# A change to a kernel

A Trainium2 kernel in raw Bass. Each change is traced through the code before it is run; then its result is given, and at the end why.

## The inputs

From the reference program:

~~~python
D_MODEL = 1024
BATCH = 1
SEQ = 512
DEPTH = 2
MLA_HEADS = 4
QK_NOPE_DIM = 128
QK_ROPE_DIM = 64
QK_HEAD_DIM = QK_NOPE_DIM + QK_ROPE_DIM
V_HEAD_DIM = 128
Q_LORA_RANK = 256
KV_LORA_RANK = 128
ROPE_THETA = 10000.0
SB_HEADS = 4
SB_HEAD_DIM = 128
D_FF = 2816
CONV_WIDTH = 3
BLOCK_Q = 128
SUB = 16
N_SUB = BLOCK_Q // SUB
EPS = 1e-6
N_MOD = 6
MLA_WIDTH = MLA_HEADS * V_HEAD_DIM
SB_WIDTH = SB_HEADS * SB_HEAD_DIM
IN_SPLITS = (Q_LORA_RANK, KV_LORA_RANK, QK_ROPE_DIM, SB_WIDTH, SB_WIDTH, SB_WIDTH, D_MODEL, D_MODEL)
D_IN = sum(IN_SPLITS)
IN_SPLIT_POINTS = [sum(IN_SPLITS[:i + 1]) for i in range(len(IN_SPLITS) - 1)]
CTX_LEN = 256
GRID_W = 64
N_MIXERS = 2
N_HEADS = 16
N_KV_HEADS = 4
HEAD_DIM = D_MODEL // N_HEADS
KV_GROUP = N_HEADS // N_KV_HEADS
ROPE_PAIRS_PER_AXIS = HEAD_DIM // 4
Q_BLOCK = 128
CONV_WIDTH_2 = 31
CONV_PAD = CONV_WIDTH_2 // 2
D_FF_2 = (((8 * D_MODEL + 2) // 3 + 255) // 256) * 256
N_CONV_LAYERS = (DEPTH + N_MIXERS - 1) // N_MIXERS
def setup_inputs(seed=0):
    out = dict(first_inputs(seed))
    for name, value in second_inputs(seed + 1).items():
        if name != "x":
            out[name + "_2"] = value
    return out
def setup_inputs(seed=0):
    import zlib
    import numpy as np
    out = dict(_drawn_inputs(seed))
    spreads = {}
    factors = {'g_norm1': 8.0,
     'b_in': 6.863,
     'g_q_lat': 8.0,
     'g_kv_lat': 8.0,
     'g_q_head': 8.0,
     'g_k_head': 8.0,
     'g_norm2': 6.708,
     'b_conv': 6.88,
     'conv_b_pw1_2': 64.0,
     'conv_b_dw_2': 200.0,
     'conv_ln_g_2': 23.632,
     'conv_ln_b_2': 64.0,
     'conv_b_pw2_2': 64.0,
     'attn_q_g_2': 64.0,
     'attn_k_g_2': 64.0,
     'ctx_2': 4.085,
     'c_ctx_2': 4.177,
     'b_mod_2': 8.0,
     'norm_g_2': 6.834,
     'conv_w_pw1_2': 2.775,
     'conv_w_dw_2': 2.767,
     'attn_wq_2': 2.731,
     'attn_wk_2': 2.722}
    for name, (base, spread) in spreads.items():
        noise = np.random.default_rng([zlib.crc32(name.encode()), seed]).standard_normal(out[name].shape)
        drawn = base * np.exp(spread * noise) if base else spread * noise
        out[name] = __import__('jax').numpy.asarray(drawn.astype(out[name].dtype))
    for name, factor in factors.items():
        out[name] = (out[name] * factor).astype(out[name].dtype)
    return out
~~~

## The kernel

This version passes the check below. Parts that the changes do not touch are left out, as marked.

~~~python
import math
import numpy as np
import concourse.bass as bass
from concourse import mybir
ALU = mybir.AluOpType
ACT = mybir.ActivationFunctionType
AX = mybir.AxisListType
F32 = mybir.dt.float32
F32R = mybir.dt.float32r
I32 = mybir.dt.int32
P = 128
EPS = 1e-6
# ... lines 13 to 20 left out
        self.at = {}
# ... lines 22 to 27 left out
    def mark(self, name, *event, by=1):
        self.raised[name] = self.raised.get(name, 0) + by
        assert (name, event) not in self.at, (name, event)
        self.at[name, event] = self.raised[name]
        return self.sems[name], by
    def ready(self, name, *event):
        if self.known is None:
            return self.sems[name], self.at.get((name, event), 1)
        return self.sems[name], self.known[name, event]
def constants(theta, rope_half, seq, grid_w, pairs):
    i = np.arange(P)
    cols, at = [], {}
    def put(name, a):
        at[name] = (sum(c.shape[1] for c in cols), a.shape[1])
# ... lines 42 to 62 left out
def write(nc, a, out, tally):
    mark, ready = tally.mark, tally.ready
    _, SEQ, D = a["x"].shape
    CTX = a["ctx_2"].shape[1]
    DEPTH = a["w_in"].shape[0]
    KD = D // P
    QL = a["g_q_lat"].shape[1] // P
    HEADS, NOPE, ROPE = 4, 128, 64
    FF = a["w_down"].shape[1]
    FC = FF // P
    FH = FC // 2
    PARTS = ((0, 6), (6, FH))
    QT = SEQ // P
    KVH, HD = 4, 64
    G_HEADS = a["attn_wq_2"].shape[2] // HD
    TAPS = a["conv_w_dw_2"].shape[1]
    QUADS = 4
# ... lines 80 to 130 left out
    def const(name, lo=0, n=None):
        c, w = CST[name]
        return cst[:, c + lo:c + (w if n is None else lo + n)]
    KB = 1024
    small = sb("small", [48])
    tap_cols = sb("tap_cols", [4, QUADS, KD])
# ... lines 137 to 139 left out
    X = sb("X", [KD, SEQ])
# ... lines 141 to 147 left out
    SV, SY, ST, SR = (sb(n, [SEQ]) for n in ("stat_v", "stat_y", "stat_t", "stat_r"))
# ... lines 149 to 157 left out
    MOD_COLS = 4 * 512
    mod_w = nc.alloc_sbuf_tensor_at("mod_w", [P, MOD_COLS], F32, offset=int(kc_base))
    mod_row = nc.alloc_sbuf_tensor_at("mod_row", [P, 512], F32, offset=int(kc_base + 4 * MOD_COLS))
# ... lines 161 to 163 left out
    def at(name, kb, shape, dt=F32):
        size = int(np.prod(shape)) * 4
        assert kb * KB + size <= 80 * KB, name
        return nc.alloc_sbuf_tensor_at(name, [P, *shape], dt, offset=int(base + kb * KB))
# ... lines 168 to 210 left out
    TMP = {**{("one", i): x for i, x in enumerate(TB)}, **{("both", i): x for i, x in enumerate(JT)}}
# ... lines 212 to 217 left out
    DIAG = at("DIAG", 49, [DIAGONALS, P])
    UQ_LAST = nc.alloc_sbuf_tensor_at("UQ_last", [P, 4, UQ_W], F32, offset=int(hl_base - 4 * KD * SEQ))
    CV_SUM = nc.alloc_sbuf_tensor_at("CV_sum", [P, SPAN], F32, offset=int(tmp_base - 12 * SEQ * 2))
# ... lines 221 to 227 stand in the diff
    v_parts = at("v_parts", 56, [KT, KVH, 3, HD], F32R)
    heads_in = [at(f"heads_in{i}", 74 + 2 * i, [SEQ]) for i in range(3)] + [spare]
    p2 = [nc.alloc_sbuf_tensor_at(f"p2{i}", [P, SEQ + CTX], F32, offset=int(hl_base + 8 * KB + 3 * KB * i)) for i in range(2)]
    p2 += [at(f"p2{i}", 74 + 3 * (i - 2), [SEQ + CTX]) for i in (2, 3)]
    y2_out = nc.alloc_sbuf_tensor_at("y2_out", [P, SEQ], F32, offset=int(tmp_base + 3 * KB))
    p2.append(nc.alloc_sbuf_tensor_at("p24", [P, SEQ + CTX], F32, offset=int(tmp_base)))
    rs2 = [small[:, 32 + i:33 + i] for i in range(5)]
# ... lines 235 to 242 left out
    nm = [small[:, 8 + i:9 + i] for i in range(3)]
    rs = [small[:, 16 + i:17 + i] for i in range(3)]
    ri = [small[:, 24 + i:25 + i] for i in range(3)]
    PS = nc.alloc_psum_tensor("PS", [P, 8, 512], F32)
    TOKENS = {"x": tuple(small[:, QT * i:QT * (i + 1)] for i in range(4)),
              "c": tuple(small[:, 16 + 2 * i:18 + 2 * i] for i in range(4))}
    HEAD_TOKENS = tuple(small[:, 2 * QT * i:2 * QT * (i + 1)] for i in range(4))
    pieces = [], []
    for row, n, src, dup in vec_rows:
        while n:
            k = min(n, P - row % P)
            o = stage[row % P:row % P + k, row // P, :]
# ... lines 255 to 261 left out
    for n in (["bank_full%d" % b for b in range(8)] + ["bank_free%d" % b for b in range(8)]
              + ["raw_in%d" % r for r in range(RAW)]
              + ["w0_in%d" % i for i in range(KD)] + SIGNALS):
        tally.sems[n] = nc.alloc_semaphore(n)
    bank_of, use_of, uses = tally.banks, {}, {}
    holder, turn_of = {}, {"work": 0}
    slabs, split_no, release = [], {}, {}
    def full(job):
        return ready("bank_full%d" % bank_of[job], *job)
    def free(job):
        return tally.sems["bank_free%d" % bank_of[job]], use_of[job]
    def fill(job):
        return mark("bank_full%d" % bank_of[job], *job)
    def empty(job):
        return tally.sems["bank_free%d" % bank_of[job]], 1
    def bank(job, n=SEQ):
        if n > SEQ:
            return banks2(job, n)
        return PS[:, bank_of[job], 0:n]
    def banks2(job, n):
        b = bank_of[job]
        return PS[:, b:b + 2, :].rearrange("p b n -> p (b n)")[:, 0:n]
# ... lines 284 to 291 stand in the diff
        if not isinstance(tag, tuple):
            return "x"
        return tag[1][-1] if tag[0] == "post" else "c" if tag[-1] == "c" else "x"
# ... lines 295 to 298 left out
    def head_in(job):
        return heads_in[attention_jobs.index(job) % len(heads_in)]
# ... lines 301 to 317 left out
    def _(pe):
        def begin(job, ring="work"):
            if ring in ("work", "pair"):
                size = 2 if ring == "pair" else 1
                b = turn_of["work"]
                b += b % size
                b %= 6
                turn_of["work"] = (b + size) % 6
            else:
                b, size = {"stat": 6, "mod": 7}[ring], 1
            begin_at(job, b, size)
        def begin_at(job, b, size):
            bank_of[job] = b
            use_of[job] = uses[b] = uses.get(b, 0) + 1
            for x in range(b, b + size):
                if holder.get(x):
                    pe.wait_ge(*free(holder[x]))
                holder[x] = job
# ... lines 336 to 349 left out
        def gemm(job, w, xh, xl, n, cols=slice(0, P), start=True, stop=True, each=None):
# ... lines 351 to 364 left out
        def both(job, w, i, cols, x, c, first, last, streams="xc"):
# ... lines 366 to 370 left out
        def linear_both(job, src, c_tag, kind="split"):
# ... lines 372 to 442 left out
        def stat(job, parts, n, matrix="ones", ring=None):
            for ev, lo, hi, first, final in parts:
# ... lines 445 to 449 left out
                mm = pe.matmul(bank(job, n), const(matrix)[lo:hi, :], SQ[i][lo:hi, 0:n], start=first, stop=final,
                               skip_group_check=True)
# ... lines 452 to 509 left out
        def start_mods(*blocks, every=2):
            before = None
            for of in blocks:
                if before in MOD_ACC and of not in MOD_ACC:
                    finish(before)
                    before = None
# ... lines 516 to 521 left out
                before = of
# ... lines 523 to 529 left out
        def mod_total(block_of):
# ... lines 531 to 533 left out
            for j in range(4):
                mm = pe.matmul(PS[32 * j:32 * j + 1, bank_of[job], :], const("ones", 0, 1),
                               MOD_ACC[block_of][:, 512 * j:512 * (j + 1)], start=True, stop=True,
                               skip_group_check=True)
# ... lines 538 to 653 left out
        def down(name, w_src, half, n, stat_tag, after=None):
# ... lines 655 to 682 left out
        def conv_both():
# ... lines 684 to 694 left out
            def other_chunks():
                pe.wait_ge(*ready("chunks_added"))
                for s, ring in (("x", "stat"), ("c", "mod")):
                    begin(("mean", s), ring)
                    pe.matmul(bank(("mean", s), NS[s]), const("ones"), CV_SUM[:, at_s[s]], start=True, stop=False,
                              skip_group_check=True)
            quad_taps(KD - 1, other_chunks)
            pe.wait_ge(*free(("taps", KD - 1)))
            for s in ("x", "c"):
                pe.matmul(bank(("mean", s), NS[s]), const("ones"), CV[:, KD - 1, at_s[s]], start=False, stop=True,
                          skip_group_check=True).then_inc(*fill(("mean", s)))
# ... lines 706 to 717 left out
        def quad_taps(j, between=None):
# ... lines 719 to 722 left out
            if last:
                pe.wait_ge(*free(("pw1a", "x", j)))
                pe.wait_ge(*ready("diagonals"))
                for i in range(DIAGONALS):
                    lag = own_to(j) + i
                    for at_s, o in parts:
                        pe.matmul(o, DIAG[:, i, :], U[j % 2][:, at_s.start + lag:at_s.stop + lag], start=i == 0, stop=False,
                                  skip_group_check=True)
# ... lines 731 to 733 left out
            else:
                pe.wait_ge(*ready("shifted", j, 3, 3))
            pe.wait_ge(*ready("tap_weights", j))
            for at_s, o in parts:
                for q in range(QUADS):
                    lag = 4 * q
                    for g in range(4):
                        mm = pe.matmul(o[32 * g:32 * g + 32, :], WQ[j % 2][:, q, g, :],
                                       (UQ_LAST if last else UQ)[:, g, at_s.start + lag:at_s.stop + lag],
                                       start=q == 0 and not last, stop=q == QUADS - 1, skip_group_check=True)
# ... lines 744 to 747 left out
        def attention_inputs():
            tag, c_tag = ("n", 1, "x"), ("n", 1, "c")
            wk = lambda p: a["attn_wk_2"][0, :, p * P:(p + 1) * P]
# ... lines 751 to 757 stand in the diff
                        linear_both(job, a["attn_wv_2"][0, :, g * P:(g + 1) * P], c_tag)
                    else:
# ... lines 760 to 785 stand in the diff
            job, sums, ev = ("swap2", name, g), ("ss", *one), one
            begin(sums, "stat")
            pe.wait_ge(*ready("squares", ev))
            sq = SQ[len(tally.squares) % 2]
            tally.squares.append(ev)
            tally.square_free[ev] = lambda: full(sums)
            for t in range(QT):
# ... lines 793 to 799 stand in the diff
            stat(("ss", "k2", "c", g), [(("k2", "c", g), 0, P, True, True)], CTX, "blocks")
        def values_turned(job, n):
            begin(("turned", *job))
            pe.wait_ge(*free(("v2", "x", job[-1]) if job[0] == "v2" else job))
            for t in range(n // P):
                c = slice(t * P, (t + 1) * P)
                src = (vt[job[-1] % 2] if job[0] == "v" else head_in(job) if job[1] == "x" else vt_c[job[-1]])
                mm = pe.transpose(bank(("turned", *job))[:, c], src[:, c], const("ident"))
            mm.then_inc(*fill(("turned", *job)))
# ... lines 809 to 855 left out
        def stick_scores(l, h):
            for job, kbs in zip([("z", l, h, i) for i in range(3)], ((0,), (1, 3), (2,))):
# ... lines 858 to 860 left out
                for kb in kbs:
# ... lines 862 to 864 left out
                    mm = pe.matmul(o, k_sb[:, h, kb * P:(kb + 1) * P], q_sb[:, h, kb * P:], start=True, stop=True,
                                   skip_group_check=True)
# ... lines 867 to 884 left out
        def swap_halves(l, side, buf):
            for c in range(2):
# ... lines 887 to 889 left out
                pe.matmul(bank(job), const("swap_half"), buf[:, c, :], start=True, stop=True).then_inc(*fill(job))
        def stick_breaking(l):
# ... lines 892 to 903 left out
            def y(h):
# ... lines 905 to 909 left out
                for kb in range(QT):
                    mm = pe.matmul(bank(job)[:, kb * P:SEQ], v_sb[:, kb, h * P:(h + 1) * P],
                                   tl[h % 2][:, off[kb]:off[kb] + SEQ - kb * P], start=kb == 0, stop=kb == QT - 1,
                                   skip_group_check=True)
# ... lines 914 to 926 left out
        def mla(l):
            tiles = [(h, i) for h in range(HEADS) for i in range(QT)]
            def scores(h, i):
# ... lines 930 to 935 left out
                pe.matmul(bank(job, n), qr[half:half + ROPE, h // 2, tile], kr[half:half + ROPE, h // 2, 0:n],
                          start=False, stop=True, skip_group_check=True).then_inc(*fill(job))
# ... lines 938 to 995 left out
        def gqa_attend():
            tiles = [(h, i) for h in range(G_HEADS) for i in range(QT)]
            def scores(n, h, i):
# ... lines 999 to 1002 left out
                if h % 2 == 0 and i == 0:
                    pe.wait_ge(*ready("low_parts", ("q2", "x", h // 2)))
                q, b = q_parts[:, h, i * P:(i + 1) * P], bank_of[job]
                for k in (k_hi, k_lo):
                    pe.matmul(PS[:, b, :], q, k[:, g, 0:SEQ], start=k is k_hi, stop=k is k_lo, skip_group_check=True)
                    mm = pe.matmul(PS[:, b + 1, 0:CTX], q, k[:, g, SEQ:], start=k is k_hi, stop=k is k_lo,
                                   skip_group_check=True)
# ... lines 1010 to 1025 left out
            def pv(u):
                h, half = u // 2, u % 2
                job, g = ("y2", h), h * KVH // G_HEADS
                if half == 0:
                    begin(job, "mod")
                pe.wait_ge(*free(("pt2", h, 2 * half + 1)))
                pe.wait_ge(*free(("pt2_ctx", u)))
                o = bank(job)[:, half * 2 * P:(half + 1) * 2 * P]
                for kb in range(KT):
                    v = v_parts[:, kb, g, h % 2:h % 2 + 2, :].rearrange("p b d -> p (b d)")
                    pe.matmul(o, v, pt2_hi[u % 2][:, kb, :], start=kb == 0, stop=False, skip_group_check=True)
                    mm = pe.matmul(o, v, pt2_lo[u % 2][:, kb, :], start=False, stop=kb == KT - 1, skip_group_check=True)
                mm.then_inc(*(fill(job) if half == 1 else mark("pt2_used", u)))
# ... lines 1039 to 1044 stand in the diff
                    turn(n - 4, *tiles[n - 4])
            for j in range(KD):
                job = ("wo2", j)
                begin(job)
# ... lines 1049 to 1131 left out
    def _(dve):
# ... lines 1133 to 1398 left out
        def ffn_both():
            norms_to_h("f", 0)
            for lo, hi in F_GROUPS:
                for f in range(lo, hi):
# ... lines 1403 to 1408 left out
                    dve.tensor_tensor(o[:, 0:BOTH], SL[f % 2][:, :], bank(u3, BOTH), ALU.mult).then_inc(*empty(u3))
                    dve.wait_ge(*ready("g_high", "both", f))
                    low_of(gb_l[:, f - lo, :], gb_h[:, f - lo, :], i, BOTH, "g_low", "both", f)
                for j in range(KD):
# ... lines 1413 to 1418 left out
                    if lo > 0:
                        dve.wait_ge(*full(job))
                        dve.wait_ge(*free(("dn_both", 0, j)))
                        dve.tensor_tensor(YB[:, j, :], YB[:, j, :], bank(job, BOTH), ALU.add).then_inc(*empty(job))
            post_norms(("ffn", 0), 0, 9)
        def ffn_2(l, s):
# ... lines 1425 to 1427 left out
            for half in range(2):
                for f in range(half * FH, (half + 1) * FH):
# ... lines 1430 to 1435 left out
                    dve.tensor_tensor(o[:, 0:n], sl[f % 2][:, 0:n], bank(u3, n), ALU.mult).then_inc(*empty(u3))
                    dve.wait_ge(*ready("g_high", *name, f))
                    low_of(g_l[:, f % FH, 0:n], g_h[:, f % FH, 0:n], i, n, "g_low", *name, f)
                for j in range(KD):
# ... lines 1440 to 1442 left out
                    if half == 1:
# ... lines 1444 to 1446 left out
                        dve.tensor_tensor(Y[:, j, 0:n], Y[:, j, 0:n], bank(job, n), ALU.add).then_inc(*empty(job))
# ... lines 1448 to 1450 left out
        def y_to_tokens(j):
            job = ("yt", j)
            dve.wait_ge(*full(job))
            dve.tensor_copy(YT[:, :, j * P:(j + 1) * P], bank(job).rearrange("p (t c) -> p t c", c=P)).then_inc(*empty(job))
        def last_norm():
# ... lines 1456 to 1459 left out
            dve.tensor_scalar(v, PS[:, bank_of[job], 0:QT], 1.0 / D, EPS, ALU.mult, ALU.add).then_inc(*empty(job))
# ... lines 1461 to 1474 left out
        def copy_tokens(job, n):
# ... lines 1476 to 1478 left out
            dve.tensor_copy(dst[:, :, c * P:(c + 1) * P], bank(job, n).rearrange("p (t c) -> p t c", c=P))\
               .then_inc(*empty(job))
        def rope(job, buf, n):
            dve.wait_ge(*full(job))
            i, o = tmp(("rope", job))
            dve.tensor_tensor(o[:, 0:n], bank(job, n), turnS[:, 0:n], ALU.mult).then_inc(*empty(job))
# ... lines 1485 to 1489 left out
        def head_rstd(one):
            job, (v, y, t, r) = ("ss", *one), HEAD_TOKENS
            sums_over[job] = HD, newton["head"]
# ... lines 1493 to 1495 left out
            dve.tensor_scalar(v, PS[:, bank_of[job], 0:2 * QT], 1.0 / HD, EPS, ALU.mult, ALU.add).then_inc(*empty(job))
# ... lines 1497 to 1499 left out
            dve.wait_ge(*done_)
            done_ = own(dve.scalar_tensor_tensor(t, v, -0.5, t, ALU.mult, ALU.mult))
# ... lines 1502 to 1507 stand in the diff
            dve.wait_ge(*ready("turn_in"))
            jobs = attention_jobs
# ... lines 1510 to 1515 stand in the diff
                    dve.tensor_tensor(x, x, bank(row), ALU.mult).then_inc(*empty(row))
                if 1 <= i <= len(jobs):
                    if jobs[i - 1][0] == "v2":
                        values_low(jobs[i - 1], SEQ)
                        copy_tokens(("v2", "c", jobs[i - 1][-1]), CTX)
                    else:
                        name, _, g = jobs[i - 1]
                        x = head_in(jobs[i - 1])[:, :]
                        rope(("swap2", name, g), x, SEQ)
                        head_rstd(jobs[i - 1])
# ... lines 1526 to 1529 left out
        def values_low(job, n):
# ... lines 1531 to 1536 left out
            i.then_inc(*empty(("turned", *job)))
# ... lines 1538 to 1557 left out
        def vec_columns(tiles):
            for v0 in range(tiles[0], tiles[-1] + 1, 4):
# ... lines 1560 to 1563 left out
                dve.tensor_copy(vcols[:, lo:hi], bank(job, hi - lo)).then_inc(*empty(job))
# ... lines 1565 to 1595 left out
        def stick_logits(l, h):
# ... lines 1597 to 1599 left out
            for i, (lo, n) in ((1, (off[1], 512)), (2, (off[2], 256))):
# ... lines 1601 to 1607 left out
                dve.tensor_scalar(z[:, rest], o[:, rest], sc, None, ALU.mult).then_inc(*empty(job))
# ... lines 1609 to 1626 left out
        for l in range(DEPTH):
# ... lines 1628 to 1703 left out
            scale = float(NOPE + ROPE) ** -0.5
            for n in range(len(tiles) + 4):
                if n < len(tiles):
# ... lines 1707 to 1714 left out
                    dve.tensor_scalar(nm[n % 3], mx[n % 3], -scale, None, ALU.mult).then_inc(*mark("neg_max", l, h, i))
# ... lines 1716 to 1722 left out
                if n - 3 >= 0 and (n - 3) % QT == QT - 1:
# ... lines 1724 to 1726 left out
                    dve.tensor_tensor(yml_l[:, h, :], bank(job), yml_h[:, h, :].bitcast(F32), ALU.subtract)\
                       .then_inc(*empty(job))
# ... lines 1729 to 1732 left out
            for p in range(KD // 2):
# ... lines 1734 to 1738 left out
                for j in (2 * p, 2 * p + 1):
# ... lines 1740 to 1742 left out
                    dve.tensor_tensor(o[:, :], bank(("bm", l, j)), sgm[2 * (j % 2)][:, :], ALU.mult)\
                       .then_inc(*empty(("bm", l, j)))
# ... lines 1745 to 1747 left out
                    dve.tensor_tensor(s_[:, :], bank(("bs", l, j)), s_[:, :], ALU.mult).then_inc(*empty(("bs", l, j)))
# ... lines 1749 to 1752 left out
            def add_to_x(job, g, j):
                dve.wait_ge(*full(job))
                dve.scalar_tensor_tensor(X[:, j, :], bank(job), g, X[:, j, :], ALU.mult, ALU.add).then_inc(*empty(job))
# ... lines 1756 to 1764 left out
            for half in range(2):
                for f in range(half * FH, (half + 1) * FH):
                    ups = [("up", l, s, f) for s in range(2)]
                    tok = [None, None]
                    for tap in (1, 0):
                        for s in range(2):
# ... lines 1771 to 1782 left out
                            else:
                                ins.then_inc(*empty(ups[s]))
# ... lines 1785 to 1802 left out
                    mods_before("load c")
                if half == 1 - l:
                    mod_out(*((1, 1) if l == 0 else (2, 0)))
# ... lines 1806 to 1820 stand in the diff
                dve.wait_ge(*ready("y2_other", h))
                if h >= 2:
                    dve.wait_ge(*ready("y2_low", h // 2 - 1))
                dve.tensor_tensor(y2_out[rows, :], bank(("y2", h))[rows, :], ST[rows, :], ALU.add).then_inc(*empty(("y2", h)))
            if 0 <= n - 1 < len(tiles):
                dve.wait_ge(*free(("s2", *tiles[n - 1])))
                if n - 1 >= 5:
                    dve.wait_ge(*ready("p2_scaled", *tiles[n - 6]))
                dve.reciprocal(ri2[(n - 1) % 5], rs2[(n - 1) % 5]).then_inc(*mark("sum_inverse", n - 1))
            if 0 <= n - 5 < len(tiles):
# ... lines 1831 to 1833 left out
                dve.tensor_tensor(pt2_lo[u % 2][:, 0:QT, cols], bank(job).rearrange("p (k c) -> p k c", c=P),
                                  pt2_hi[u % 2][:, 0:QT, cols].bitcast(F32), ALU.subtract).then_inc(*empty(job))
                if n % 2 == 0:
                    dve.wait_ge(*ready("pt2_high", "ctx", u))
                    dve.tensor_tensor(pt2_lo[u % 2][:, QT:, :], bank(("pt2_ctx", u)).rearrange("p (k c) -> p k c", k=KT - QT),
                                      pt2_hi[u % 2][:, QT:, :].bitcast(F32), ALU.subtract).then_inc(*empty(("pt2_ctx", u)))
# ... lines 1840 to 1851 left out
    def _(act):
# ... lines 1853 to 1860 left out
        def ahead(key):
            for k, i in slabs_ahead(key, done):
# ... lines 1863 to 1867 left out
                act.activation(high, src, ACT.Copy).then_inc(*mark("w_high", k))
# ... lines 1869 to 1876 left out
        def evict(job, o, n, func=ACT.Copy, bias=None, scale=1.0):
# ... lines 1878 to 1881 left out
            act.activation(o, bank(job, n), func, scale=scale, **kw).then_inc(*empty(job))
        def square(event, src, n, rows=slice(0, P), bias=0.0):
            if event[1] == KD - 2 and ("ss", event[0]) in sums_over:
                ln_and_exp()
            if event[0] in SUMMED and event[1] == 0:
# ... lines 1887 to 1889 left out
                act.activation(STATS[stream(job)][0][:, 0:n], src, ACT.Square, bias=bias).then_inc(*mark("squares", event))
# ... lines 1891 to 1895 left out
            act.activation(SQ[i % 2][rows, 0:n], src, ACT.Square, bias=bias).then_inc(*mark("squares", event))
            sq_n[0] += 1
        def root(job, n):
# ... lines 1899 to 1909 left out
            act.activation(y[:, 0:n], y[:, 0:n], ACT.Exp, scale=-0.5).then_inc(*mark("stat_y", job))
        def head_root(job):
# ... lines 1912 to 1919 left out
            act.activation(y, y, ACT.Exp, scale=-0.5).then_inc(*mark("stat_y", job))
# ... lines 1921 to 1948 left out
        def conv_both():
# ... lines 1950 to 1972 left out
            for s in ("x", "c"):
                for c in range(KD):
                    act.wait_ge(*(free(("mean", s)) if c == KD - 1 else ready("centred", s, c)))
# ... lines 1976 to 1982 left out
            for s in ("x", "c"):
                for c in range(KD):
                    act.wait_ge(*ready("ln_pre", ("ln", s), c))
                    o = tb((("ln", s), c))[:, 0:NS[s]]
                    act.wait_ge(*own(silu(o, o, bias=vec("ln_b", c))))
                    act.activation(h_of(("ln", s))[0][:, c, :], o, ACT.Copy).then_inc(*mark("h_high", ("ln", s), c))
# ... lines 1989 to 2000 left out
        def ffn_both():
            norms_to_h("f", 0, lambda c: ready("x_new", ("conv", "c"), c))
            for lo, hi in F_GROUPS:
                for f in range(lo, hi):
# ... lines 2005 to 2011 left out
                    if f == lo and lo > 0:
                        act.wait_ge(*full(("dn_both", F_GROUPS[F_GROUPS.index((lo, hi)) - 1][0], KD - 1)))
# ... lines 2014 to 2025 left out
        def high_of(o, event, n, name, *e):
            act.activation(o, tb(event)[:, 0:n], ACT.Copy).then_inc(*mark(name, *e))
        def ffn_2(l, s):
            n, tag, name = NS[s], ("f", l, s), ("dn", 2, l, s)
            norm_to_h(tag, n, lambda c: col(2, l, s, 3, c))
            for half in range(2):
# ... lines 2032 to 2042 left out
                for j in range(KD):
# ... lines 2044 to 2048 left out
                    else:
# ... lines 2050 to 2054 left out
                        act.activation(sl[j % 2][:, :], Y[:, j, :], ACT.Identity, scale=DER[2, l][:, 3 * KD + j, 0:1])\
                           .then_inc(*mark("y_gained", j))
            job, y = ("ss", ("post", ("ffn", 1, "x"))), small[:, QT:2 * QT]
            ln_and_exp()
            act.wait_ge(*full(job))
# ... lines 2060 to 2068 stand in the diff
                    square(("k2", "c", g), k_ctx[:, g, :], CTX)
                if i < len(jobs):
                    name, _, c = job = jobs[i]
                    ahead(job)
                    o = head_in(job)[:, :]
                    if i >= len(heads_in):
                        act.wait_ge(*head_in_free(jobs[i - len(heads_in)]))
                    if name != "q2":
                        act.wait_ge(*full(job))
                        act.activation(k_ctx[:, c, :] if name == "k2" else vt_c[c][:, :], bank(job, BOTH)[:, SEQ:], ACT.Copy)
# ... lines 2079 to 2086 left out
                if 1 <= i <= len(jobs):
                    if jobs[i - 1][0] != "v2":
                        head_root(("ss", *jobs[i - 1]))
                    else:
                        c = jobs[i - 1][-1]
                        turned = ("turned", *jobs[i - 1])
                        act.wait_ge(*full(turned))
                        act.activation(v_parts[:, 0:QT, 2 * c:2 * c + 2, 0, :],
                                       bank(turned).rearrange("p (t g d) -> p t g d", t=QT, g=2), ACT.Copy)\
# ... lines 2096 to 2103 stand in the diff
            act.wait_ge(*free(("r", *job)))
            if name == "k2":
                for e in range(2):
                    for d in range(2):
                        i = act.activation(k_hi[d * HD:(d + 1) * HD, 2 * g + e, 0:SEQ], src[e * HD:(e + 1) * HD, :], ACT.Copy)
            else:
                for e in range(2):
                    i = act.activation(q_parts[e * HD:(e + 1) * HD, 2 * g + e, :], src[e * HD:(e + 1) * HD, :], ACT.Copy)
# ... lines 2112 to 2126 left out
        for l in range(DEPTH):
# ... lines 2128 to 2166 left out
            def log_part(h):
# ... lines 2168 to 2170 left out
                act.wait_ge(*own(act.activation(o, o, ACT.Exp)))
                act.activation(o, o, ACT.Ln, bias=1.0).then_inc(*mark("log_part", l, h))
            def stick_weights(h):
                for i in range(3):
                    act.wait_ge(*free(("c", l, h, i)))
                act.activation(tl[h % 2][:, :], zs[h % 2][:, :], ACT.Exp).then_inc(*mark("stick_w", l, h))
            def ysb_high(h):
                act.wait_ge(*full(("ysb", l, h)))
                act.activation(ysb_h[:, h, :], bank(("ysb", l, h)), ACT.Copy).then_inc(*mark("ysb_high", l, h))
# ... lines 2180 to 2215 left out
            scale = float(NOPE + ROPE) ** -0.5
            for n in range(len(tiles) + 4):
                if n < len(tiles):
# ... lines 2219 to 2223 left out
                    act.activation(pr[n % 3][:, 0:w], bank(("s", l, h, i), w), ACT.Exp, bias=nm[n % 3], scale=scale,
                                   accum_out=rs[n % 3]).then_inc(*empty(("s", l, h, i)))
# ... lines 2226 to 2231 left out
                if n - 3 >= 0 and (n - 3) % QT == QT - 1:
                    h = (n - 3) // QT
                    act.wait_ge(*full(("ym", l, h)))
                    act.activation(yml_h[:, h, :], bank(("ym", l, h)), ACT.Copy).then_inc(*mark("ym_high", l, h))
# ... lines 2236 to 2255 left out
            for half in range(2):
                for f in range(half * FH, (half + 1) * FH):
                    if f >= 2:
                        act.wait_ge(*ready("hidden", l, f - 2))
                    for s in range(2):
# ... lines 2261 to 2263 left out
                        act.activation(cv[f % 2][s][:, :], bank(job), ACT.Identity, bias=vec(("b_conv", l), s * FC + f),
                                       scale=vec(("w_conv", l), 2 * 2 * FC + s * FC + f))\
# ... lines 2266 to 2272 left out
                for j in range(KD):
# ... lines 2274 to 2276 left out
                    if half == 1:
# ... lines 2278 to 2280 left out
                        square((("n1", l + 1) if l + 1 < DEPTH else ("n", 0, "x"), j), X[:, j, :], SEQ)
                        if l == 1:
                            act.wait_ge(*free(("x_t", "c", j)))
                            square((("n", 0, "c"), j), XS["c"][:, j, 0:CTX], CTX)
                if l == 1 and half == 0:
                    load_x("c")
        conv_both()
# ... lines 2288 to 2304 stand in the diff
                act.wait_ge(*full(job))
                if n % 2 == 0 and u >= 2:
                    act.wait_ge(*(full(("y2", (u - 2) // 2)) if u % 2 == 1 else ready("pt2_used", u - 2)))
                act.activation(pt2_hi[u % 2][:, 0:QT, cols], bank(job).rearrange("p (k c) -> p k c", c=P), ACT.Copy)\
                   .then_inc(*mark("pt2_high", n - 4))
                if n % 2 == 1:
                    act.wait_ge(*full(("pt2_ctx", u)))
                    act.activation(pt2_hi[u % 2][:, QT:, :], bank(("pt2_ctx", u)).rearrange("p (k c) -> p k c", k=KT - QT),
                                   ACT.Copy).then_inc(*mark("pt2_high", "ctx", u))
            if 10 <= n < len(tiles) + 7 and n % QT == 2:
# ... lines 2315 to 2319 left out
                act.activation(ST[rows, :], bank(("y2", h))[other, :], ACT.Copy).then_inc(*mark("y2_other", h))
            if n >= 16 and n % 8 == 0:
                j = (n - 16) // 8
                act.wait_ge(*free(("y2", 2 * j + 1)))
                act.activation(y2_h[:, j, :], y2_out[:, :], ACT.Copy).then_inc(*mark("y2_high", j))
# ... lines 2325 to 2333 left out
    def _(pool):
        for i, (o, src) in enumerate(pieces[1]):
            pool.dma_start(o, src).then_inc(*mark("vec_in_rest", *([i] if i + 1 < len(pieces[1]) else []), by=16))
        for d, one in enumerate(slabs):
# ... lines 2338 to 2345 left out
        for g in range(4):
            for i in range(4):
                one = pool.tensor_copy(tap_cols[32 * i:32 * i + 32, g, :, :],
                                       w_dw[32 * g:32 * g + 32, PE_FIRST + i:PE_FIRST + i + 4 * QUADS - 3:4, :])
                one.then_inc(*mark("tap_cols", g, i))
                pool.wait_ge(*ready("tap_cols", g, i))
# ... lines 2352 to 2354 left out
        for i in range(DIAGONALS):
            pool.tensor_scalar(DIAG[:, i, :], const("ident"), vec("w_dw", (own_to(KD - 1) + i) * KD + KD - 1), None, ALU.mult)\
                .then_inc(*mark("diagonals", *([i] if i < DIAGONALS - 1 else [])))
        for j in range(KD):
# ... lines 2359 to 2362 left out
            pool.tensor_tensor(WQ[j % 2][:, :, :, :], fold, w, ALU.mult).then_inc(*mark("tap_weights", j))
# ... lines 2364 to 2367 left out
        pool.wait_ge(*ready("head_scaled", "k2", "c", KVH // 2 - 1))
        pool.wait_ge(*free(("turned", "v2", "c", 1)))
        for e in range(2):
            at_e = slice(e * HD, (e + 1) * HD)
            src = k_ctx[at_e, 0:KVH // 2, :]
            for d in range(2):
                pool.wait_ge(*own(pool.tensor_copy(k_hi[d * HD:(d + 1) * HD, e::2, SEQ:], src), "k", e, d))
# ... lines 2375 to 2385 left out
        for n in range(G_HEADS * QT):
            h, i = divmod(n, QT)
            pool.wait_ge(*ready("sum_inverse", n))
# ... lines 2389 to 2391 left out
    def _(sp):
# ... lines 2393 to 2403 left out
        sp.dma_start(pos_i[:, :], a["positions"][0:1, :].broadcast_to([P, SEQ])).then_inc(*mark("pos_in", by=16))
# ... lines 2405 to 2416 left out
        def shifted_copies(j):
# ... lines 2418 to 2426 left out
            for g in range(4):
                for i in range(4):
                    sp.dma_start(UQ[32 * i:32 * i + 32, g, 0:w],
                                 U[j % 2][32 * g:32 * g + 32, PE_FIRST + i:PE_FIRST + i + w])\
                      .then_inc(*mark("shifted", j, g, i, by=16))
        number = {s[0]: i for i, s in enumerate(slabs)}
        before = None
        for n, (key, src, k, w, kind) in enumerate(slabs):
            while mod_units and n >= (before[2] + 5 if before else 4):
                block_of, r, _ = unit = mod_units.pop(0)
                if before:
                    if before[0] in MOD_ACC:
                        sp.wait_ge(*ready("mod_sum", *before[0:2]))
                    elif before[1] == KD - 1:
                        sp.wait_ge(*full(("mod", *before[0])))
                    else:
                        sp.wait_ge(*ready("mod_w_used", *before[0:2]))
                before = unit
# ... lines 2445 to 2464 left out
            sp.dma_start(out[0, t * P:(t + 1) * P, :], XT[:, t, :]).then_inc(*mark("stored", t, by=16))
        sp.wait_ge(*ready("stored", QT - 1))
    block_cm.__exit__(None, None, None)
# ... lines 2468 to 2474 stand in the diff
NAMES = ("x c positions w_ada b_ada g_norm1 w_in b_in g_q_lat w_uq g_kv_lat w_ukv g_q_head g_k_head w_branch_mla "
         "w_branch_sb w_out g_norm2 w_up w_conv b_conv w_down c_2 ctx_2 c_ctx_2 w_mod_2 b_mod_2 norm_g_2 "
# ... lines 2477 to 2493 left out
~~~

## The check

Each version is built for the chip and then run in the instruction-level simulator with its race detector on. The run must end, and the outputs must be finite and agree with the reference within bounds. A version can fail by a data race, a semaphore race, a deadlock, NaN or inf, wrong values, a read of memory that it has not written, or a refusal by the build. The simulator fills memory that was never written with NaN and refuses most reads of bytes that still belong to an earlier tile.

## Change 1, to the kernel above

~~~diff
--- before.py
+++ after.py
@@ -221,7 +221,7 @@
     F_GROUPS = [(max(0, hi - 4), hi) for hi in range(FC - 4 * (FC // 4), FC + 1, 4) if hi > 0]
     gb_h, gb_l = at("gb_h", 0, [4, BOTH], F32R), at("gb_l", 12, [4, BOTH], F32R)
     YB = at("YB", 24, [KD, BOTH])
-    vt_c = [at(f"vt_c{i}", 16 + i, [CTX]) for i in range(2)]
+    vt_c = [mod_row[:, CTX * i:CTX * (i + 1)] for i in range(2)]
     KT = (SEQ + CTX) // P
     q_parts = at("q_parts", 0, [2 * KD, SEQ], F32R)
     k_hi, k_lo = at("k_hi", 32, [KVH, SEQ + CTX], F32R), at("k_lo", 44, [KVH, SEQ + CTX], F32R)
@@ -284,8 +284,8 @@
     MOD_BLOCKS = 6 * D // MOD_COLS
     mod_units, mod_events, mods_at = [], [], {}
     sums_over = {}
-    attention_jobs = ([("k2", "x", p) for p in range(KVH // 2)] + [("v2", "x", i) for i in range(2)]
-                      + [("q2", "x", j) for j in range(KD)])
+    q_jobs, v_jobs = [("q2", "x", j) for j in range(KD)], [("v2", "x", i) for i in range(2)]
+    attention_jobs = [("k2", "x", p) for p in range(KVH // 2)] + q_jobs[4:6] + v_jobs[0:1] + q_jobs[6:] + v_jobs[1:2] + q_jobs[0:4]
     CTX_HEADS = KVH // 2 + 2
     def stream(job):
         tag = job[1]
@@ -751,7 +751,7 @@
             linear_pair_both(tag, *((("k2", "x", p), wk(p), "split") for p in range(2)))
             jobs = attention_jobs
             head_stat(jobs[0])
-            for i in range(2, len(jobs) + 2):
+            for i in range(2, len(jobs) + 1):
                 if i < len(jobs):
                     name, _, g = job = jobs[i]
                     if name == "v2":
@@ -760,26 +760,22 @@
                         linear(job, job, a["attn_wq_2"][0, :, g * P:(g + 1) * P], SEQ)
                 if i < len(jobs) and jobs[i - 2][0] != "v2":
                     head_rows(jobs[i - 2])
-                if i <= len(jobs):
-                    one = jobs[i - 1]
-                    if one[0] == "v2":
-                        values_turned(one, SEQ)
-                        values_turned(("v2", "c", one[-1]), CTX)
-                    else:
-                        head_stat(one)
-                if i >= len(jobs):
+                one = jobs[i - 1]
+                if one[0] == "v2":
+                    values_turned(one, SEQ)
+                    values_turned(("v2", "c", one[-1]), CTX)
+                else:
+                    head_stat(one)
+                if i == len(jobs):
                     head_rows(jobs[i - 2])
                 if 0 <= i - CTX_HEADS < KVH // 2:
                     ctx_key_stat(i - CTX_HEADS)
         def head_rows(one):
             job = ("r", *one)
             begin(job, "mod")
-            pe.wait_ge(*ready("stat_r", one))
+            pe.wait_ge(*ready("spread", one))
             for t in range(QT):
-                for e in range(2):
-                    mm = pe.matmul(PS[e * HD:(e + 1) * HD, bank_of[job], t * P:(t + 1) * P],
-                                   HEAD_TOKENS[3][:, 2 * t + e:2 * t + e + 1].broadcast_to([P, HD]), const("ident"),
-                                   start=True, stop=True, skip_group_check=True)
+                mm = pe.transpose(bank(job)[:, t * P:(t + 1) * P], ST[:, t * P:(t + 1) * P], const("ident"))
             mm.then_inc(*fill(job))
         def head_stat(one):
             name, _, g = one
@@ -793,7 +789,10 @@
                 mm = pe.matmul(PS[:, bank_of[sums], 2 * t:2 * t + 2], sq[:, t * P:(t + 1) * P], const("blocks")[:, 0:P:HD],
                                start=t == 0, stop=True, skip_group_check=True)
             mm.then_inc(*fill(sums))
-            begin(job)
+            if one in attention_jobs[-2:]:
+                begin_at(job, 4 + attention_jobs[-2:].index(one), 1)
+            else:
+                begin(job)
             pe.wait_ge(*free(one))
             pe.matmul(bank(job), const("swap_pair"), head_in(one)[:, :], start=True, stop=True).then_inc(*fill(job))
         def ctx_key_stat(g):
@@ -1039,6 +1038,8 @@
             for n in range(len(tiles) + 7):
                 if n < len(tiles):
                     scores(n, *tiles[n])
+                if n == 1:
+                    head_rows(attention_jobs[-1])
                 if n >= 8 and n % 2 == 0:
                     pv((n - 8) // 2)
                 if 0 <= n - 4 < len(tiles):
@@ -1502,6 +1503,12 @@
             dve.wait_ge(*done_)
             newton["head"] = after(dve.scalar_tensor_tensor(r, t, 1.5, y, ALU.add, ALU.mult), "stat_r", one)
             dve.wait_ge(*newton["head"])
+        def row_minimum(n):
+            job = ("s2", *tiles[n])
+            dve.wait_ge(*full(job))
+            if n >= 3:
+                dve.wait_ge(*free(("s2", *tiles[n - 3])))
+            dve.tensor_reduce(nm[n % 3], banks2(job, SEQ + CTX), AX.X, ALU.min).then_inc(*mark("neg_max2", *tiles[n]))
         def attention_inputs():
             norms_to_h("n", 1, "one")
             dve.tensor_scalar(vec("q_g"), vec("q_g"), -float(HD) ** -0.5, None, ALU.mult).then_inc(*mark("query_gain"))
@@ -1510,6 +1517,9 @@
             for i in range(len(jobs) + 2):
                 if i < len(jobs):
                     ahead(jobs[i])
+                if i == len(jobs) + 1:
+                    row_minimum(0)
+                    row_minimum(1)
                 if i >= 2 and jobs[i - 2][0] != "v2":
                     x, row = head_in(jobs[i - 2])[:, :], ("r", *jobs[i - 2])
                     dve.wait_ge(*full(row))
@@ -1806,15 +1816,11 @@
         mod_out(2, 1)
         conv_both()
         ffn_both()
+        tiles = [(h, i) for h in range(G_HEADS) for i in range(QT)]
         attention_inputs()
-        tiles = [(h, i) for h in range(G_HEADS) for i in range(QT)]
         for n in range(len(tiles) + 10):
-            if n < len(tiles):
-                job = ("s2", *tiles[n])
-                dve.wait_ge(*full(job))
-                if n >= 3:
-                    dve.wait_ge(*free(("s2", *tiles[n - 3])))
-                dve.tensor_reduce(nm[n % 3], banks2(job, SEQ + CTX), AX.X, ALU.min).then_inc(*mark("neg_max2", *tiles[n]))
+            if 2 <= n < len(tiles):
+                row_minimum(n)
             if 11 <= n < len(tiles) + 8 and n % QT == 3:
                 h = (n - 11) // QT
                 rows = slice(h % 2 * HD, (h % 2 + 1) * HD)
@@ -2060,9 +2066,23 @@
             act.activation(y, PS[:, bank_of[job], 0:QT], ACT.Ln, scale=1.0 / D, bias=const("eps")).then_inc(*mark("stat_ln", job))
             act.wait_ge(*ready("stat_ln", job))
             act.activation(y, y, ACT.Exp, scale=-0.5).then_inc(*mark("stat_y", job))
+        def spread_root(one, before):
+            act.wait_ge(*ready("stat_r", one))
+            if before:
+                act.wait_ge(*full(("r", *before)))
+            act.activation(ST[:, :].rearrange("p (h d) -> p h d", d=HD), HEAD_TOKENS[3].unsqueeze(2).broadcast_to([P, 2 * QT, HD]),
+                           ACT.Copy).then_inc(*mark("spread", one))
+        def exponentials(n):
+            job = ("s2", *tiles[n])
+            act.wait_ge(*ready("neg_max2", *tiles[n]))
+            if n >= 5:
+                act.wait_ge(*full(("pt2_ctx", (n - 5) // 2)))
+                act.wait_ge(*ready("sum_inverse", n - 5))
+            act.activation(p2[n % 5][:, :], banks2(job, SEQ + CTX), ACT.Exp, bias=nm[n % 3], scale=-1.0,
+                           accum_out=rs2[n % 5]).then_inc(*empty(job))
         def attention_inputs():
             norms_to_h("n", 1, lambda c: ready("x_new", ("ffn", 0, "c"), c))
-            jobs = attention_jobs
+            jobs, last_spread = attention_jobs, None
             for i in range(len(jobs) + 2):
                 g = i - CTX_HEADS
                 if 0 <= g < KVH // 2:
@@ -2096,8 +2116,14 @@
                            .then_inc(*mark("v_high", c))
                 if 0 <= g < KVH // 2:
                     root(("ss", "k2", "c", g), CTX)
+                if i == len(jobs) + 1:
+                    exponentials(0)
+                    exponentials(1)
                 if i >= 2 and jobs[i - 2][0] != "v2":
                     high_parts(jobs[i - 2])
+                if 1 <= i <= len(jobs) and jobs[i - 1][0] != "v2":
+                    spread_root(jobs[i - 1], last_spread)
+                    last_spread = jobs[i - 1]
         def high_parts(job):
             name, _, g = job
             src = head_in(job)
@@ -2288,17 +2314,11 @@
         squares_of_x(("f", 0, "x"), SEQ, lambda c: ready("x_new", ("conv", "x"), c))
         ffn_both()
         squares_of_x(("n", 1, "x"), SEQ, lambda c: ready("x_new", ("ffn", 0, "x"), c))
+        tiles = [(h, i) for h in range(G_HEADS) for i in range(QT)]
         attention_inputs()
-        tiles = [(h, i) for h in range(G_HEADS) for i in range(QT)]
         for n in range(len(tiles) + 9):
-            if n < len(tiles):
-                job = ("s2", *tiles[n])
-                act.wait_ge(*ready("neg_max2", *tiles[n]))
-                if n >= 5:
-                    act.wait_ge(*full(("pt2_ctx", (n - 5) // 2)))
-                    act.wait_ge(*ready("sum_inverse", n - 5))
-                act.activation(p2[n % 5][:, :], banks2(job, SEQ + CTX), ACT.Exp, bias=nm[n % 3], scale=-1.0,
-                               accum_out=rs2[n % 5]).then_inc(*empty(job))
+            if 2 <= n < len(tiles):
+                exponentials(n)
             if 0 <= n - 4 < len(tiles):
                 job, u = ("pt2", *tiles[n - 4]), (n - 4) // 2
                 cols = slice(n % 2 * P, (n % 2 + 1) * P)
@@ -2468,7 +2488,7 @@
 BLOCK_1_SLABS = set("kv kr ql q ukv uq k v gm gs bm bs wo up".split())
 SIGNALS = """const_in vec_in vec_in_rest mod_w_in mod_w_used mod_sum c_in pos_in x_in turn_in c_act angle sines
 w_high w_low w_low_pool w_used squares squares_used sums stat_ln stat_y h_pre h_high h_low x_new pads chunks_added shifted_too shifted_late
-diagonals shifted tap_weights tap_cols centred ln_pre stat_r
+diagonals spread shifted tap_weights tap_cols centred ln_pre stat_r
 g_high g_low hidden gate conv_last rotated kr_scaled qr_scaled kv_scaled kv_high kv_low ql_scaled ql_high
 ql_low minus_abs log_part log_terms stick_w ysb_high neg_max p_scaled pt_used ym_high merged merged_high
 merged_low head_scaled high_parts low_parts ctx_parts v_high pt2_high neg_max2 p2_scaled sum_inverse pt2_used query_gain y2_high y2_other y2_low y_gained out_rows stored dve_chain act_chain""".split()
~~~

### Trace

1. Hunks in order.
- `vt_c` moves from `at(...,16+i)` to the two 256-column halves of `mod_row`.
- `attention_jobs` becomes k0 k1 q4 q5 v0 q6 q7 v1 q0 q1 q2 q3 (indices 0 to 11).
- PE `attention_inputs` ends at i=12, and the last `head_rows` moves out of it.
- `head_rows` transposes `ST` on signal `spread`, into bank 7.
- `head_stat` pins the swaps of q2 and q3 to banks 4 and 5.
- `gqa_attend` calls `head_rows(q3)` at n=1.
- DVE gains `row_minimum`; n=0 and n=1 run at i=13, the rest in the main loop.
- ACT gains `spread_root` (writes `ST`) and `exponentials`; n=0 and n=1 run at i=13.
- `SIGNALS` gains `spread`.

2. `vt_c`. `mod_row` is [P,512] F32 and CTX is 256, so the halves 0:256 and 256:512 fill it. `mod_out(2, 1)` is issued on DVE before `conv_both()`, so the modulation rows are finished by then. The hidden mod code prevents a fuller check.

3. Does the transpose give the same rows? `ST` viewed as (h d), d=64, holds r[p,h]. Block t covers columns 128t to 128t+127, thus h=2t for d 0..63 and h=2t+1 for the rest. The transpose puts r[token,2t+e] in partitions 64e..64e+63, columns of tile t, which is what the removed matmuls wrote. Both operands are F32 in SBUF and the output is one PSUM bank. `unsqueeze(2).broadcast_to([P,8,64])` is a step-0 source for ACT, which matches the 512 outputs.

4. PE trips. i=2: linear q4, head_rows(k0), head_stat(k1). i=4: linear v0, head_rows(q4), head_stat(q5), `ctx_key_stat(0)`. i=5: linear q6, head_rows(q5), values of v0, `ctx_key_stat(1)`. i=11: linear q3, head_rows(q1), head_stat(q2). i=12: head_stat(q3), head_rows(q2). Then scores(0), scores(1), head_rows(q3). Each of the ten non-v jobs gets one row.

5. Can the tail deadlock? DVE at i=13 waits `full(("s2",0,0))` and `full(("s2",0,1))`, both ahead of head_rows(q3) on PE. These need low parts of q0 (index 8), issued by DVE at i=10. ACT at i=13 waits `neg_max2`, then goes on to `high_parts(q3)`, which waits on DVE's multiply by row q3. PE's `spread` for q3 comes from ACT at i=12. If scores took banks 4 and 5, the wait would be on `rope` at DVE i=12, still earlier. No cycle appears in the printed waits.

6. Banks 4 and 5: `begin_at` waits for `holder[x]`. The holder of bank 4 at i=11 could be linear q3, emptied by ACT's eviction at i=11, before `head_root(q2)`. The wait can be met. `use_of` counts the use in `uses[b]` as `begin` does.

7. `small`: `nm` is columns 8..10, and `HEAD_TOKENS[1]` is 8..15. `row_minimum(0)` writes 8 at DVE i=13, after `head_rstd(q3)` read y and `dve.wait_ge(*newton["head"])`. ACT wrote y before `stat_y`, which DVE waited on. `rs2` starts at 32, beyond token columns 24..31 that `spread_root` reads. These are ordered.

8. `p2[0]`, `p2[1]` lie in `hl_base + 8 KB` on, 3 KB each. ACT writes them after `neg_max2`, which follows scores, which follow every linear on PE. MATMULs complete in program order, per the Trainium skill's TensorE page, so the low half of h is read out. `p2[2]` at 74..77 and `p2[3]` at 77..80 overlap `heads_in`; their writes at n=2 and 3 follow `neg_max2` of DVE's main loop, thus after every low part.

9. `ST` itself. Between spreads, ACT waits `full(("r", *before))`, so PE has read the previous one, and `stat_r` gives the new r. After a v job `last_spread` keeps the older q job, which is right. `y2_other` writes `ST` from n=10, long after PE's read at n=1. Who else writes `ST` during attention inputs?

10. The context keys. ACT at i=4 runs `root(("ss", "k2", "c", 0), CTX)`; its printed last line writes `y[:, 0:n]` at full width, with signal `stat_y`. `stream(job)` takes tag=job[1]="k2", not a tuple, so it returns "x". `SV, SY, ST, SR` are named stat_v, stat_y, stat_t, stat_r, and every four-part set here is unpacked (v, y, t, r), as in `HEAD_TOKENS`. The `STATS` table and the full-width Newton step are left out; `head_rstd` shows its pattern: t is overwritten from v and t, then r is formed from t and y.

11. If the full-width step uses the stream "x" set, DVE at i=4 writes `ST[:, 0:256]` for context key 0. Order on DVE: multiply by row q4, rope(q5), `head_rstd(q5)` (raises `stat_r`), then the left-out lines 1526 to 1529, where the context keys' `head_scaled` would fit. Order on ACT: head_root(q5), root of context 0 (`stat_y`), high_parts(q4), `spread_root(q5, q4)`.

12. What orders the two? `spread_root(q5)` waits `stat_r` of q5, raised before DVE's context step, and `full(("r",q4))`, raised by PE before `ctx_key_stat(0)`. `high_parts(q4)` waits on the multiply at the top of DVE's i=4. None of these waits for the context Newton step. DVE in turn waits on ACT for nothing later than `stat_y`, which ACT raises before the spread. So ACT's write of `ST` and DVE's write and read of t would be unordered, and so would PE's transposes at i=5 against DVE's write. Before the change the rows read `HEAD_TOKENS[3]` in `small`, with no such sharing.

13. At i=5, jobs[4] is v0, so there is no spread. Context 1's sums come after head_rows(q5) on PE, so that Newton step is ordered against the read. The spread of q6, at ACT i=6, waits `stat_r` of q6, after DVE's i=5. Only the i=4 pair is open.

14. Weighing. Arithmetic, slots, banks, waits of the tail and `small` all close. The one open place is `ST`, shared between the new spread and the context-key rstd at trip 4; the printed `stream` and names point to a real conflict, though the deciding line is left out. The forecast is a data race between ACT's `spread_root(q5)` and DVE's context-key Newton step on `ST`. A pass remains possible if that step uses other scratch.

Verdict before the run: it fails with a data race (chance of passing: 42 in 100).

### Result

The version failed with a data race.

~~~text
RaceCondition: Single-core race (core 0)
WRITE(stat_t) without proper synchronization with prior op WRITE(stat_t) which is Activation instruction #1246, but this WRITE is only synchronized with Activation instructions through #1243.
Prior Instruction I-25345 : ACT Activation wait:S[bank_full7]>=22 out=[dt.float32@stat_t_set:[[512, 128], [1, 512]]] in=[dt.float32@small_set+24:[[48, 128], [1, 8], [0, 64]], 0, 1, 0] func=ActivationFunctionType.Copy  update:S[spread]++1
Current Instruction I-20848 : DVE TensorTensor wait:S[stat_y]>=41 out=[dt.float32@stat_t_set:[[512, 128], [1, 256]]] in=[dt.float32@stat_y_set:[[512, 128], [1, 256]], dt.float32@stat_y_set:[[512, 128], [1, 256]]] op=AluOpType.mult  update:S[dve_chain]++1
~~~

## Trying a fix

Steps 10 to 12 found it: ACT I-25345, the `spread_root` copy waiting `bank_full7` at 22, and DVE I-20848, the 256-column multiply waiting `stat_y` at 41, both write `stat_t`. ACT must wait for DVE's context-key work, likely closed by `head_scaled`, the event Pool already awaits.

~~~diff
--- before.py
+++ after.py
@@ -2123,4 +2123,6 @@
                     high_parts(jobs[i - 2])
                 if 1 <= i <= len(jobs) and jobs[i - 1][0] != "v2":
+                    if 0 <= g < KVH // 2:
+                        act.wait_ge(*ready("head_scaled", "k2", "c", g))
                     spread_root(jobs[i - 1], last_spread)
                     last_spread = jobs[i - 1]
~~~

At trip 4 the spread of q5 now follows the context key's last use of `ST`; at trip 5 there is no spread, and context 1 is ordered through its sums after the row read. ACT issues `stat_y` before the new wait, so no cycle shows. The risk is that left-out lines raise `head_scaled` for context 0 a trip later, which would deadlock, or that the early score tiles hide another race. A pass is somewhat more likely than not. Chance of passing: 73 in 100.

The patched version passed the check.

The run confirms that the race is gone and no deadlock replaced it, in the simulator, not on a chip. The wait cures the fault. The DVE lines that raise `head_scaled` are left out, so that its event for key 0 follows DVE's last use of `ST` was a guess, which the pass agrees with. "the event Pool already awaits" is false: Pool awaits key 1's, the patch key 0's. ACT's spread of q5 no longer overlaps that context step.

## Why change 1 failed

The rule, two writes of the same bytes with no semaphore path between them, comes from the message. Before the change `head_rows` read `HEAD_TOKENS[3]` in `small`, so the rows did not share `ST`.

A chip would be exposed too (not run): engines run in parallel and order only through semaphores, as the Trainium skill's architecture page states. DVE could corrupt q5's spread for token tiles 0 and 1, or ACT could corrupt the Newton temporary.

The trace in hindsight. The forecast was right. Step 12 decided it: "None of these waits for the context Newton step". The product of `stat_y` with itself is not in the trace: step 10 names only a write of t from v and t.

Steps 10 and 11 rested on the left-out `STATS` table and Newton lines; the result settles that doubt.

Step 2 does not say where the old place of `vt_c`, 16 to 18 KB, lies: in `q_parts`. A row is 512 × 4 = 2 KB, so those bytes are row 8 alone, still q4's.

Step 10 overreaches in "every four-part set here is unpacked (v, y, t, r)": among the printed lines `head_rstd` alone shows that unpacking.

Step 6 names a possible holder of bank 4 by guess. Step 13's trip, i=4, agrees with two ACT copies of a q job between #1243 and #1246. The message names one pair, so it does not test step 13's "Only", but the patched version, which adds a wait at that trip alone, passed the check.

To carry over. When a change borrows a tile as scratch, list every other access to its bytes, in whatever trip, and for each pair on different engines with a write in it find the semaphore path that orders the two.
